# A change to a kernel

A Trainium2 kernel in Tile. Each change is traced through the code before it is run; then its result is given, and at the end why.

## The inputs

From the reference program:

~~~python
D_MODEL = 1024
BATCH = 1
SEQ = 512
DEPTH = 2
HEAD_DIM = 64
A_HEADS = 6
A_PATTERNS = ((128, 1), (512, 4), (2048, 16))
B_HEADS = 5
B_QK_DIM = 32
B_V_DIM = 64
C_HEADS = 5
C_Q_RANK = 192
C_KV_RANK = 128
C_NOPE_DIM = 64
C_ROPE_DIM = 32
C_V_DIM = 64
C_ROPE_THETA = 10000.0
ROPE_THETA = 500000.0
ROPE_FRACTION = 4
IN_COLS = (A_HEADS * HEAD_DIM, A_HEADS * HEAD_DIM, A_HEADS * HEAD_DIM,
           B_HEADS * 2 * B_QK_DIM, B_HEADS * 2 * B_QK_DIM, B_HEADS * B_V_DIM,
           C_Q_RANK, C_KV_RANK, C_ROPE_DIM)
IN_WIDTH = sum(IN_COLS)
MIX_WIDTH = A_HEADS * HEAD_DIM + B_HEADS * B_V_DIM + C_HEADS * C_V_DIM
N_EXPERTS = 16
CAPACITY_FACTOR = 2
EXPERT_FF = 1408
Q_BLOCK = 128
NORM_EPS = 1e-6
SUBLN_EPS = 1e-5
NEG_INF = -1e30
kernel_name = 'hybrid_dilated_diff_mla_ec_encoder'
_drawn_inputs = setup_inputs
def setup_inputs(seed: int = 0) -> dict:
    key = jax.random.key(seed)
    ks = jax.random.split(key, 24)
    f32 = jnp.float32
    def nrm(k, shape, fan_in):
        return jax.random.normal(k, shape, f32) * (fan_in ** -0.5)
    def gain(k, shape):
        return 1.0 + 0.02 * jax.random.normal(k, shape, f32)
    x = jax.random.normal(ks[0], (BATCH, SEQ, D_MODEL), f32)
    offsets = jax.random.randint(ks[1], (BATCH, 1), 0, 1024)
    positions = (jnp.arange(SEQ, dtype=jnp.int32)[None, :] + offsets).astype(jnp.int32)
    return {
        'x': x,
        'positions': positions,
        'attn_norm_g': gain(ks[2], (DEPTH, D_MODEL)),
        'w_in': nrm(ks[3], (DEPTH, D_MODEL, IN_WIDTH), D_MODEL),
        'lam_q1': 0.1 * jax.random.normal(ks[4], (DEPTH, B_QK_DIM), f32),
        'lam_k1': 0.1 * jax.random.normal(ks[5], (DEPTH, B_QK_DIM), f32),
        'lam_q2': 0.1 * jax.random.normal(ks[6], (DEPTH, B_QK_DIM), f32),
        'lam_k2': 0.1 * jax.random.normal(ks[7], (DEPTH, B_QK_DIM), f32),
        'diff_subln_g': gain(ks[8], (DEPTH, B_V_DIM)),
        'mla_q_norm_g': gain(ks[9], (DEPTH, C_Q_RANK)),
        'mla_w_uq': nrm(ks[10], (DEPTH, C_Q_RANK, C_HEADS * (C_NOPE_DIM + C_ROPE_DIM)), C_Q_RANK),
        'mla_kv_norm_g': gain(ks[11], (DEPTH, C_KV_RANK)),
        'mla_w_ukv': nrm(ks[12], (DEPTH, C_KV_RANK, C_HEADS * (C_NOPE_DIM + C_V_DIM)), C_KV_RANK),
        'dil_out_g': gain(ks[13], (DEPTH, A_HEADS * HEAD_DIM)),
        'mla_out_g': gain(ks[14], (DEPTH, C_HEADS * C_V_DIM)),
        'w_out': nrm(ks[15], (DEPTH, MIX_WIDTH, D_MODEL), MIX_WIDTH),
        'ffn_norm_g': gain(ks[16], (DEPTH, D_MODEL)),
        'w_router': nrm(ks[17], (DEPTH, D_MODEL, N_EXPERTS), D_MODEL),
        'w_gate': nrm(ks[18], (DEPTH, N_EXPERTS, D_MODEL, EXPERT_FF), D_MODEL),
        'w_up': nrm(ks[19], (DEPTH, N_EXPERTS, D_MODEL, EXPERT_FF), D_MODEL),
        'w_down': nrm(ks[20], (DEPTH, N_EXPERTS, EXPERT_FF, D_MODEL), EXPERT_FF),
        'final_norm_g': gain(ks[21], (D_MODEL,)),
    }
def setup_inputs(seed=0):
    import zlib
    import numpy as np
    out = dict(_drawn_inputs(seed))
    spreads = {}
    factors = {'lam_q1': 2.934,
     'lam_q2': 7.34,
     'lam_k2': 3.576,
     'diff_subln_g': 4.299,
     'mla_q_norm_g': 4.434,
     'mla_kv_norm_g': 2.698,
     'dil_out_g': 3.372,
     'mla_out_g': 3.927,
     'ffn_norm_g': 3.528,
     'final_norm_g': 2.776}
    for name, (base, spread) in spreads.items():
        noise = np.random.default_rng([zlib.crc32(name.encode()), seed]).standard_normal(out[name].shape)
        drawn = base * np.exp(spread * noise) if base else spread * noise
        out[name] = __import__('jax').numpy.asarray(drawn.astype(out[name].dtype))
    for name, factor in factors.items():
        out[name] = (out[name] * factor).astype(out[name].dtype)
    return out
~~~

## The kernel

This version passes the check below. Parts that the changes do not touch are left out, as marked.

~~~python
import math
from contextlib import ExitStack
import numpy as np
import concourse.bass as bass
import concourse.tile as tile
from concourse import mybir
from concourse.masks import make_identity
from concourse._compat import with_exitstack
F32 = mybir.dt.float32
F32R = mybir.dt.float32r
I32 = mybir.dt.int32
U32 = mybir.dt.uint32
AF = mybir.ActivationFunctionType
ALU = mybir.AluOpType
AX = mybir.AxisListType
PSUM = bass.MemoryType.PSUM
DRAM = bass.MemoryType.DRAM
P = 128
S = 512
D = 1024
L = 2
NT = S // P
KD = D // P
E = 16
FF = 1408
NJ = FF // P
CAP = 64
SLOT = 3072
RING = 3
EXTRA = 12
SEQ = "xxxxx0xxxx21hxxx"
TLAG = 2
W_AT = [59, 60, 62, 63, 64, 65, 67, 68]
FILL = {n: 2 for n in range(70, 80)}
SPAN = 2 * FF
LAG = 4
FIRST = 256
PB = 9
RB = 24
SA = 64 ** -0.5
SB = 32 ** -0.5
SC = 96 ** -0.5
BIG = 1.0e30
TWO_PI = 6.283185
INV_A = [1.0, 0.193922758102417, 0.03760603070259094, 0.00729266507551074, 0.001414213445968926,
         0.00027424818836152554, 5.3182957344688475e-05, 1.0313385246263351e-05]
INV_B = [1.0, 0.03760603070259094, 0.001414213445968926, 5.3182957344688475e-05]
INV_C = [1.0, 0.5623413324356079, 0.3162277638912201, 0.17782793939113617, 0.10000000149011612,
# ... lines 49 to 51 left out
SHUF_A = [i ^ 8 if i < 16 else i for i in range(32)]
SHUF_B = [i ^ 4 if i < 8 else i for i in range(32)]
SHUF_C = [i ^ 16 for i in range(32)]
PG_Q, PG_KV, PG_MIX, PG_LAM, PG_WR, PG_FFN, PG_N = 0, 2, 3, 11, 139, 267, 275
CN_INV, CN_MIXS, CN_MIXE, CN_BS, CN_REST, CN_N = 0, 1, 17, 81, 86, 89
ORDER = [6, 11, 7, 12, 8, 13, 9, 14, 10, 15, 0, 1, 2, 3, 4, 5]
def twelve_bits(v, n):
    out, rest = [], v
    for _ in range(n):
        m, e = math.frexp(rest)
        piece = math.ldexp(math.floor(m * 4096.0), e - 12)
        out.append(piece)
        rest -= piece
    return out
@with_exitstack
def body(ctx, tc, x_in, pos, w_in, w_uq, w_ukv, w_out, w_gate, w_up, w_down, gatt, gfin, params, consts, band, sel, out):
    nc = tc.nc
    cp = ctx.enter_context(tc.tile_pool(name="cp", bufs=1))
    ring = ctx.enter_context(tc.tile_pool(name="ring", bufs=1, reuse_waits="tile"))
    pp = ctx.enter_context(tc.tile_pool(name="pp", bufs=8, space=PSUM))
    dp = ctx.enter_context(tc.tile_pool(name="dp", bufs=1, space=DRAM))
    uid = [0]
    def nm(s):
        uid[0] += 1
        return f"{s}_{uid[0]}"
    def bank():
        return pp.tile([P, 512], F32, tag="ps", name=nm("ps"))
    state = {"extra": None}
    def slot(tag):
        return ring.tile([P, SLOT], F32, tag=tag, name=nm("slot"))
    def load(src, a, b):
        s = state["extra"]()
        v = s[:, : a * b].rearrange("p (a b) -> p a b", a=a)
        ins = nc.sync.dma_start(v, src)
        tc.keep_in_program_order(ins)
        return v
    cn = cp.tile([P, CN_N], F32, name="cn")
    x = cp.tile([P, NT, D], F32, name="x")
    gcol = cp.tile([P, L, KD], F32, name="gcol")
# ... lines 91 to 93 left out
    mhalf = cp.tile([P, 8], F32, name="mhalf")
    nc.vector.memset(mhalf, -0.5)
    ident = cp.tile([P, P], F32, name="ident")
    make_identity(nc, ident)
    ones = cp.tile([P, 1], F32, name="ones")
    nc.vector.memset(ones, 1.0)
    iota = cp.tile([P, P], F32, name="iota")
    tab_d = dp.tile([6, P, S], F32, name="tab_d")
    xs_d = [dp.tile([S, D], F32, name=f"xs_d{l}") for l in range(L)]
    bst_d = [dp.tile([P, 20, S], F32, name=f"bst_d{l}") for l in range(L)]
    ast_d = [dp.tile([6, P, 3, S], F32, name=f"ast_d{l}") for l in range(L)]
    def power(pool, v, n):
        r = pool.tile([P, 8], F32, tag="rr", bufs=RB, name=nm("r"))[:, :n]
        nc.gpsimd.tensor_tensor(r, v, mhalf[:, :n], op=ALU.pow)
        return r
    def row_rstd(pool, ss, n, eps):
        v = pool.tile([P, 8], F32, tag="rr", bufs=RB, name=nm("v"))[:, :1]
        nc.vector.tensor_scalar(v, ss, 1.0 / n, eps, op0=ALU.mult, op1=ALU.add)
        return power(pool, v, 1)
    def make_angles(pool):
        iota_i = pool.tile([P, S], I32, tag="P", bufs=PB, name="iota_i")[:, :P]
        nc.gpsimd.iota(iota_i, pattern=[[1, P]], base=0, channel_multiplier=0)
        nc.gpsimd.tensor_copy(iota, iota_i)
        sl = pool.tile([P, 6 * P], F32, tag="pt", bufs=4, name="sl")
        nc.sync.dma_start(sl, sel)
        w = [pool.tile([P, S], F32, tag="P", bufs=PB, name=f"tabw{i}").rearrange("p (a b) -> p a b", a=4) for i in range(2)]
# ... lines 120 to 124 left out
        V = nc.vector
        def frac(t):
            yield V.tensor_copy(ni, t)
            yield V.tensor_copy(nf, ni)
            yield V.tensor_sub(t, t, nf)
        def wrap(t):
            yield V.tensor_scalar(nf, t, 0.5, None, op0=ALU.is_gt)
            yield V.tensor_sub(t, t, nf)
            yield V.tensor_scalar(nf, t, -0.5, None, op0=ALU.is_lt)
            yield V.tensor_add(t, t, nf)
# ... lines 135 to 155 left out
        def sines():
            got = []
            for src, tag in ((f, "w0"), (u, "w1")):
                wide = pool.tile([P, S], F32, tag=tag, name=f"wide_{tag}")
                nc.gpsimd.memset(wide, 0.0)
                for t in range(NT):
                    q = slice(32 * t, 32 * t + 32)
                    nc.scalar.activation(wide[q, t * P : (t + 1) * P], src[q], AF.Sin, scale=TWO_PI)
                got.append(wide)
            return sl, got[0], got[1]
        return steps(), sines
    def make_tables(tabs, sl, cs, sn):
        for i in range(6):
            pt = bank()
            nc.tensor.matmul(pt, sl[:, i * P : (i + 1) * P], cs if i % 2 == 0 else sn, start=True, stop=True)
            q = slice(0, P) if i < 4 else slice(64, 96)
            if i % 2 == 0:
                nc.vector.tensor_scalar(tabs[i][q], pt[q], cn[q, CN_REST + i // 2 : CN_REST + i // 2 + 1], None, op0=ALU.add)
            else:
                nc.vector.tensor_copy(tabs[i][q], pt[q])
            nc.scalar.dma_start(tab_d[i, q], tabs[i][q])
    def attention(l, ap, wk, op):
        lam_init = 0.8 - 0.6 * math.exp(-0.3 * l)
        tab_c = ap.tile([P, 2, S], F32, name="tab_c")
        pg = ap.tile([P, PG_N], F32, name="pg")
        bandt = ap.tile([P, 896], F32, name="bandt")
        uq0 = ap.tile([P, 480], F32, name="uq0")
        uq1 = tab_c[0:64, 1, :480]
        ukv = ap.tile([P, 5, P], F32, name="ukv")
        rb = wk.tile([P, S], F32, tag="P", bufs=PB, name="rb")
        xh = op.tile([P, KD, S], F32R, tag="big", name="xh")
        xl = [wk.tile([P, 4, S], F32R, tag="st", bufs=4, name=nm("xl")) for _ in range(2)]
        def pump(n):
            for _ in range(n):
                next(steps, None)
# ... lines 191 to 203 left out
        def fetch():
            if len(loaded) < len(plan):
                c0, n, _ = plan[len(loaded)]
                v = slot(f"s{(len(loaded) + 2) % RING}")[:, : KD * n].rearrange("p (k f) -> p k f", k=KD)
                cuts = (0, 128, n) if not loaded else (0, n)
                for a, b in zip(cuts, cuts[1:]):
                    nc.sync.dma_start(v[:, :, a:b], w_in[l, :, c0 + a : c0 + b].rearrange("(k p) f -> p k f", p=P))
                loaded.append(v)
# ... lines 212 to 222 left out
        def weigh(i):
            if i < len(chunks):
                gi, cols, ks = chunks[i]
                for a, m in cols:
                    v = loaded[gi][:, ks[0] : ks[-1] + 1, a : a + m]
                    g = gcol[:, l, ks[0] : ks[-1] + 1].unsqueeze(2).to_broadcast([P, len(ks), m])
                    tc.keep_in_program_order(nc.gpsimd.tensor_tensor(v, v, g, op=ALU.mult))
        def split(i):
# ... lines 231 to 234 left out
            w = wk.tile([P, 2 * KD * P], F32R, tag="pt", bufs=4, name=nm("w"))[:, : 2 * len(ks) * n].rearrange("p (c k f) -> p c k f", c=2, k=len(ks))
# ... lines 236 to 243 left out
        def turn_x(t):
            for h in range(2):
                pt = bank()
                for k in range(4):
                    nc.tensor.transpose(pt[:, k * P : (k + 1) * P], x[:, t, (h * 4 + k) * P : (h * 4 + k + 1) * P], ident)
                pv = pt.rearrange("p (k s) -> p k s", k=4)
                hv = xh[:, h * 4 : h * 4 + 4, t * P : (t + 1) * P]
                nc.scalar.copy(hv, pv)
                nc.vector.tensor_tensor(xl[h][:, :, t * P : (t + 1) * P], pv, hv.bitcast(F32), op=ALU.subtract)
        def row_norms():
            ss = wk.tile([P, 8], F32, tag="rr", bufs=RB, name=nm("ss"))[:, :NT]
            for t in range(NT):
                junk = wk.tile([P, D], F32, tag="pt", bufs=4, name=nm("junk"))
                nc.scalar.activation(junk, x[:, t, :], AF.Square, accum_out=ss[:, t : t + 1])
            v = wk.tile([P, 8], F32, tag="rr", bufs=RB, name=nm("v"))[:, :NT]
            nc.vector.tensor_scalar(v, ss, 1.0 / D, 1e-6, op0=ALU.mult, op1=ALU.add)
            return power(wk, v, NT)
        def spread(r):
            b = bank()
            for t in range(NT):
                nc.tensor.matmul(b[:, t * P : (t + 1) * P], r[:, t : t + 1].to_broadcast([P, P]), ident, start=True, stop=True)
            nc.scalar.copy(rb, b)
# ... lines 266 to 277 left out
        def get_lam():
            lam4 = ap.tile([P, 2], F32, name="lam4")
            ljunk = ap.tile([P, 32], F32, name="ljunk")
            for i in range(2):
                a = PG_LAM + 64 * i
                tc.keep_in_program_order(nc.vector.tensor_mul(ljunk, pg[:, a : a + 32], pg[:, a + 32 : a + 64]))
                nc.vector.tensor_reduce(lam4[:, i : i + 1], ljunk, axis=AX.X, op=ALU.add)
            nc.scalar.activation(lam4, lam4, AF.Exp)
            nc.vector.tensor_sub(neglam, lam4[:, 1:2], lam4[:, 0:1])
            nc.vector.tensor_scalar(neglam, neglam, lam_init, None, op0=ALU.subtract)
            tc.keep_in_program_order(nc.vector.tensor_mul(mixg, pg[:, PG_MIX : PG_MIX + 8], cn[:, CN_MIXS + 8 * l : CN_MIXS + 8 * l + 8]))
        def rope(ps, dst, lo, hi, cos, sin, scale, shuf):
            raw = wk.tile([P, S], F32, tag="w0", name=nm("raw"))
            nc.vector.scalar_tensor_tensor(raw[lo:hi], ps, scale, rb[lo:hi], op0=ALU.mult, op1=ALU.mult)
            sw = wk.tile([P, S], F32, tag="w1", name=nm("sw"))
            nc.vector.stream_shuffle(sw[lo:hi], raw[lo:hi], shuf)
            rc = wk.tile([P, S], F32, tag="w2", name=nm("rc"))
            nc.gpsimd.tensor_tensor(rc[lo:hi], raw[lo:hi], cos[lo:hi], op=ALU.mult)
            nc.vector.tensor_tensor(sw[lo:hi], sw[lo:hi], sin[lo:hi], op=ALU.mult)
            nc.vector.tensor_tensor(dst, rc[lo:hi], sw[lo:hi], op=ALU.add)
        cqn2 = ap.tile([P, 2, S], F32, name="cqn")
        cqn = [cqn2[:, 0], tab_c[0:64, 0], cqn2[:, 1]]
        krope = ap.tile([P, 2, S], F32R, name="krope")
        vA = ap.tile([P, NT, 384], F32, name="vA")
        vB = ap.tile([P, NT, 320], F32, name="vB")
        vC = ap.tile([P, NT, 320], F32, name="vC")
        neglam = cp.tile([P, 1], F32, tag="neglam", name=nm("neglam"))
        mixg = cp.tile([P, KD], F32, tag="mixg", name=nm("mixg"))
        sq, cqr = {}, {}
        tabs = []
        def post_c(i, m):
            def go(b):
                n = min(m, 64) if i == 1 else m
                sq[i] = wk.tile([P, S], F32, tag="P", bufs=PB, name=nm("sq"))
                cqr[i] = wk.tile([P, S], F32, tag="P", bufs=PB, name=nm("cqr"))
                nc.vector.tensor_tensor(cqr[i][:n], b[:n], rb[:n], op=ALU.mult)
                nc.scalar.activation(sq[i][:n], cqr[i][:n], AF.Square)
                if i == 1:
                    roped = wk.tile([P, S], F32, tag="w3", name=nm("roped"))[64:96]
                    rope(b[64:96], roped, 64, 96, tabs[4], tabs[5], 1.0, SHUF_C)
                    nc.scalar.copy(krope[64:96, 0], roped)
                    nc.vector.tensor_tensor(krope[64:96, 1], roped, krope[64:96, 0].bitcast(F32), op=ALU.subtract)
            return go
        def c_sums():
            ps = bank()
            for t in range(NT):
                q = slice(t * P, (t + 1) * P)
                nc.tensor.matmul(ps[:, t : t + 1], sq[0][:, q], ones, start=True, stop=False)
                nc.tensor.matmul(ps[:, t : t + 1], sq[1][:64, q], ones[:64], start=False, stop=True)
                nc.tensor.matmul(ps[:, 4 + t : 5 + t], sq[2][:, q], ones, start=True, stop=True)
            v = wk.tile([P, 8], F32, tag="rr", bufs=RB, name=nm("v"))
            nc.vector.tensor_scalar(v[:, 0:4], ps[:, 0:4], 1.0 / 192, 1e-6, op0=ALU.mult, op1=ALU.add)
            nc.vector.tensor_scalar(v[:, 4:8], ps[:, 4:8], 1.0 / 128, 1e-6, op0=ALU.mult, op1=ALU.add)
            sq["r"] = power(wk, v, 8)
        def c_scale():
            for i0, i1, parts in ((0, 4, ((0, P, PG_Q), (1, 64, PG_Q + 1))), (4, 8, ((2, P, PG_KV),))):
                b = bank()
                for t in range(NT):
                    nc.tensor.matmul(b[:, t * P : (t + 1) * P], sq["r"][:, i0 + t : i0 + t + 1].to_broadcast([P, P]), ident, start=True, stop=True)
                for i, n, g in parts:
                    nc.vector.scalar_tensor_tensor(cqn[i][:n], cqr[i][:n], pg[:n, g : g + 1], b[:n], op0=ALU.mult, op1=ALU.mult)
        def c_values():
            for t in range(NT):
                pv = bank()
                nc.tensor.matmul(pv[:, :320].rearrange("p (h c) -> p h c", h=5), cqn[2][:, t * P : (t + 1) * P], ukv[:, :, 64:128], start=True, stop=True)
                nc.scalar.copy(vC[:, t, :], pv[:, :320])
        def halves(roped):
            hi = wk.tile([P, S], F32R, tag="P", bufs=PB, name=nm("hi"))
            lo = wk.tile([P, S], F32R, tag="P", bufs=PB, name=nm("lo"))
            nc.scalar.copy(hi, roped)
            nc.vector.tensor_tensor(lo, roped, hi.bitcast(F32), op=ALU.subtract)
            return hi.bitcast(F32), lo.bitcast(F32)
        def post_b(j):
            def go(b):
                roped = wk.tile([P, S], F32, tag="w3", name=nm("roped"))
                rope(b, roped, 0, P, tabs[2], tabs[3], cn[:, CN_BS + j : CN_BS + j + 1], SHUF_B)
                hi, lo = halves(roped)
                for r0, r1 in ((0, P),) if j != 2 else ((0, 64), (64, P)):
                    m0, m1 = 4 * j + r0 // 32, 4 * j + r1 // 32
                    for c, part in enumerate((hi, lo, hi, lo) if m0 < 10 else (hi, hi, lo, lo)):
                        nc.sync.dma_start(bst_d[l][32 * c : 32 * c + 32, m0:m1, :].rearrange("r m s -> m r s"), part[r0:r1])
            return go
        def post_a(j):
            def go(b):
                roped = wk.tile([P, S], F32, tag="w3", name=nm("roped"))
                rope(b, roped, 0, P, tabs[0], tabs[1], -SA if j < 3 else 1.0, SHUF_A)
                for c, part in enumerate(halves(roped)):
                    for i in range(2) if j > 2 else (c,):
                        h = 2 * (j % 3)
                        nc.sync.dma_start(ast_d[l][h : h + 2, 64 * i : 64 * i + 64, 0 if j < 3 else 1 + c, :], part)
            return go
        events = {}
        def at(step, order, fn):
            events.setdefault(step, []).append((order, len(events.get(step, ())), fn))
        def head_A(h):
            st = []
            def prep(n):
                s = wk.tile([P, 4, S], F32R, tag="st", bufs=4, name=nm("sa"))
                nc.gpsimd.dma_start(s[:, 0:3, :], ast_d[l][h])
                st.append(s)
            def score(ps, t, m):
                for c in range(2):
                    nc.tensor.matmul(ps, st[0][:, 0, t * P : (t + 1) * P], st[0][:, 1 + c, :], start=(c == 0), stop=(c == 1))
            return prep, score, True, 1, vA[:, :, h * 64 : h * 64 + 64]
        def head_B(h):
            st = []
            def prep(n):
                s = wk.tile([P, 4, S], F32R, tag="st", bufs=4, name=nm("st"))
                nc.gpsimd.dma_start(s.rearrange("p (c a) s -> p c (a s)", c=2), bst_d[l].rearrange("p (c a) s -> p c (a s)", c=2)[:, :, 2 * h * S : (2 * h + 2) * S])
                st.append(s)
            def score(ps, t, m):
                nc.tensor.matmul(ps, st[0][:, m, t * P : (t + 1) * P], st[0][:, 2 + m, :], start=True, stop=True)
            return prep, score, False, 2, vB[:, :, h * 64 : h * 64 + 64]
        def head_C(h):
            qk = []
            def prep(n):
                keep = {}
                def stack():
                    qk.append(wk.tile([P, 4, S], F32R, tag="st", bufs=4, name=nm("sc")))
                    nc.gpsimd.dma_start(qk[0][64:96, 2:4], krope[64:96].bitcast(F32))
                def up():
                    bq, bk = bank(), bank()
                    nc.tensor.matmul(bq[0:96], uq0[:, h * 96 : h * 96 + 96], cqn[0], start=True, stop=False)
                    nc.tensor.matmul(bq[0:96], uq1[:, h * 96 : h * 96 + 96], cqn[1], start=False, stop=True)
                    nc.tensor.matmul(bk[0:64], ukv[:, h, 0:64], cqn[2], start=True, stop=True)
                    keep["bq"], keep["k"] = bq, bk
                def out_q():
                    keep["q"] = q = wk.tile([P, S], F32, tag="w2", name=nm("q"))
                    nc.scalar.activation(q[0:96], keep["bq"][0:96], AF.Copy, scale=-SC)
                def hold_k():
                    kr = wk.tile([P, S], F32, tag="w3", name=nm("kr"))
                    nc.scalar.copy(kr[0:64], keep["k"][0:64])
                    keep["k"] = kr
                def out_k():
                    nc.scalar.copy(qk[0][0:64, 2], keep["k"][0:64])
                    nc.vector.tensor_tensor(qk[0][0:64, 3], keep["k"][0:64], qk[0][0:64, 2].bitcast(F32), op=ALU.subtract)
                V = nc.vector if n <= 0 else nc.gpsimd
                def turn_q():
                    keep["sw"] = sw = wk.tile([P, S], F32, tag="w1", name=nm("sw"))
                    nc.vector.stream_shuffle(sw[64:96], keep["q"][64:96], SHUF_C)
                    nc.gpsimd.tensor_tensor(keep["q"][64:96], keep["q"][64:96], tab_c[64:96, 0], op=ALU.mult)
                def mul_q():
                    V.tensor_tensor(keep["sw"][64:96], keep["sw"][64:96], tab_c[64:96, 1], op=ALU.mult)
                def add_q():
                    V.tensor_tensor(keep["q"][64:96], keep["q"][64:96], keep["sw"][64:96], op=ALU.add)
                def split_q():
                    nc.scalar.copy(qk[0][0:96, 0], keep["q"][0:96])
                    V.tensor_tensor(qk[0][0:96, 1], keep["q"][0:96], qk[0][0:96, 0].bitcast(F32), op=ALU.subtract)
# ... lines 426 to 432 left out
            def score(ps, t, m):
                s = qk[0]
                for n, (i, j) in enumerate(((0, 2), (1, 2), (0, 3))):
                    nc.tensor.matmul(ps, s[:96, i, t * P : (t + 1) * P], s[:96, j], start=(n == 0), stop=(n == 2))
# ... lines 437 to 442 left out
        def small():
            return wk.tile([P, 8], F32, tag="rr", bufs=RB, name=nm("sm"))
        def least(ps, mn, t):
            if t is None:
                nc.vector.tensor_reduce(mn, ps, axis=AX.X, op=ALU.min)
            else:
                o0 = 384 - t * P
                nc.vector.tensor_tensor_reduce(out=ps, in0=ps, in1=bandt[:, o0 : o0 + S], scale=1.0, scalar=3.0e38, op0=ALU.add, op1=ALU.min, accum_out=mn)
        def expo(ps, mn, lcol):
            e = wk.tile([P, S], F32, tag="P", bufs=PB, name=nm("P"))
            nc.scalar.activation(e, ps, AF.Exp, bias=mn, scale=-1.0, accum_out=lcol)
            return e
# ... lines 455 to 457 left out
            def scores():
                for m in range(maps):
                    ps.append(bank())
                    score(ps[m], t, m)
            def maxima():
                for m in range(maps):
                    mn.append(small()[:, :1])
                    least(ps[m], mn[m], t if masked else None)
            def exps():
                if maps == 2:
                    ls.append(small()[:, :1])
                for m in range(maps):
                    es.append(expo(ps[m], mn[m], ls[m]))
                keep[n] = es[0]
            def mix():
                nc.vector.reciprocal(ls[1], ls[1])
                nc.vector.scalar_tensor_tensor(ls[1], ls[1], neglam, lcol, op0=ALU.mult, op1=ALU.mult)
                nc.vector.scalar_tensor_tensor(es[0], es[1], ls[1], es[0], op0=ALU.mult, op1=ALU.add)
# ... lines 476 to 482 left out
        def turn(n):
            m, i, t = units[n]
            e, pt = ent.pop(n), pairs[m][0][i]
            b = bank()
            for kc in range(NT):
                nc.tensor.transpose(b[:, kc * P : (kc + 1) * P], e[:, kc * P : (kc + 1) * P], ident)
            def evac():
                bv = b.rearrange("p (k s) -> p k s", k=NT)
                dv = pt[:, :, t * P : (t + 1) * P]
                if True:
                    nc.scalar.copy(dv, bv)
                else:
                    nc.vector.tensor_copy(dv, bv)
            at(n + LAG + 1, 1, evac)
        def values(m, s):
            pts, lp = pairs[m]
# ... lines 499 to 503 left out
            def copy():
                keep["o"] = oc = wk.tile([P, S], F32, tag="w3", name=nm("oc"))
                nc.scalar.copy(oc, o)
                keep["l"] = l2 = wk.tile([P, 8], F32, tag="lp", bufs=4, name=nm("l2"))
                nc.vector.tensor_mul(l2, lp, lp)
                nc.vector.tensor_mul(l2, l2, cn[:, CN_MIXE + 8 * m : CN_MIXE + 8 * m + 8])
            def back():
                keep["t"] = tk = bank()
                for t in range(NT):
                    nc.tensor.transpose(tk[:, t * P : (t + 1) * P], keep["o"][:, t * P : (t + 1) * P], ident)
            def square():
                keep["q"] = sq_ = wk.tile([P, S], F32, tag="w0", name=nm("sq"))
                nc.scalar.activation(sq_, keep["t"], AF.Square)
            def total():
                ss = wk.tile([P, 8], F32, tag="lp", bufs=4, name=nm("ss"))
                nc.vector.tensor_reduce(ss, keep["q"].rearrange("p (g c) -> p g c", c=64), axis=AX.X, op=ALU.add)
                nc.vector.scalar_tensor_tensor(ss, ss, 1.0 / 64, keep["l"], op0=ALU.mult, op1=ALU.add)
                keep["r"] = r = wk.tile([P, 8], F32, tag="lp", bufs=4, name=nm("r"))
                nc.gpsimd.tensor_tensor(r, ss, mhalf, op=ALU.pow)
            def scale():
                keep["y"] = y = wk.tile([P, S], F32, tag="w0", name=nm("y"))
                nc.vector.tensor_tensor(y.rearrange("p (g c) -> p g c", c=64), keep["t"].rearrange("p (g c) -> p g c", c=64), keep["r"].unsqueeze(2).to_broadcast([P, 8, 64]), op=ALU.mult)
            def forth():
                keep["b"] = b = bank()
                for t in range(NT):
                    nc.tensor.transpose(b[:, t * P : (t + 1) * P], keep["y"][:, t * P : (t + 1) * P], ident)
            def place():
                if m >= 6:
                    ol.append(wk.tile([P, S], F32R, tag="w1", name=nm("ol")))
                nc.scalar.activation(oh[:, m, :], keep["b"], AF.Copy, scale=mixg[:, m : m + 1])
                nc.vector.scalar_tensor_tensor(ol[m], keep["b"], mixg[:, m : m + 1], oh[:, m, :].bitcast(F32), op0=ALU.mult, op1=ALU.subtract)
            for d, o_, fn in ((1, 2, copy), (2, 6, back), (3, 2, square), (4, 2, total), (6, 2, scale), (7, 6, forth), (8, 2, place)):
                at(s + d, o_, fn)
        for pos, h in enumerate(ORDER):
            first = 8 * (pos // 2)
            n = -3 if pos == 0 else max(8, first - 7) if h < 11 else 0 if pos == 3 else first - 6
            at(n, -1, lambda pos=pos, n=n: heads[pos][0](n))
        def start(n):
            m, i, t = units[n]
            if m not in pairs:
                pairs[m] = [wk.tile([P, NT, S], F32, tag="pt", bufs=4, name=nm("pt")) for _ in range(2)], wk.tile([P, 8], F32, tag="lq", bufs=3, name=nm("lq"))
            _, score, masked, maps, _ = heads[2 * m + i]
            unit(n, score, masked, pairs[m][1][:, 2 * t + i : 2 * t + i + 1], maps, ent)
        last = len(units)
        def step(n):
            if 0 <= n < last:
                start(n)
            if 0 <= n - LAG < last:
                at(n, 4, lambda n=n: turn(n - LAG))
                if units[n - LAG][1:] == (1, NT - 1):
                    at(n + 2, 6, lambda n=n: values(units[n - LAG][0], n + 2))
            while events.get(n):
                events[n].sort(key=lambda q: q[:2])
                events[n].pop(0)[2]()
            events.pop(n, None)
        hooks = {4: c_sums, 5: get_lam, 6: c_scale, 7: c_values}
        hooks.update({i: lambda i=i: step(i - feature_major) for i in range(8, feature_major)})
        pump(100)
        held = []
        for i in range(len(chunks)):
            w, m = ready
            if i < feature_major:
                b = bank()
                passes = ((0, lambda k: xh[:, k, :]), (0, lambda k: xl[k // 4][:, k % 4, :]), (1, lambda k: xh[:, k, :]))
                order = [(j, k) for j in range(3) for k in range(KD)] if i == 0 else [(j, k) for k in range(KD) for j in range(3)]
                for n, (j, k) in enumerate(order):
                    nc.tensor.matmul(b[:m], w[:, passes[j][0], k, :m], passes[j][1](k), start=(n == 0), stop=(n == 3 * KD - 1))
            else:
                ks = chunks[i][2]
                if ks[0] == 0:
                    acc = [bank() for _ in range(NT)]
                for kk, k in enumerate(ks):
                    for t in range(NT):
                        q = slice(t * P, (t + 1) * P)
                        for j, (c, xs) in enumerate(((0, xh[:, k, q]), (1, xh[:, k, q]), (0, xl[k // 4][:, k % 4, q]))):
                            nc.tensor.matmul(acc[t][:, :m], xs, w[:, c, kk, :], start=(k == 0 and j == 0), stop=(k == KD - 1 and j == 2))
                    if kk == 0:
                        step(i - feature_major)
            if i + 1 < len(chunks):
                ready = split(i + 1)
            if i == 2:
                tab_ab = wk.tile([P, 4, S], F32, tag="pt", bufs=4, name="tab_ab")
# ... lines 586 to 592 left out
            if i < feature_major:
                held.append((posts[i], b))
                if i == 1:
                    spread(rstd)
                if i > 0:
                    for fn, b in held:
                        fn(b)
                    held = []
            elif ks[-1] == KD - 1:
                dst = vB if chunks[i][0] == 5 else vA
                for t in range(NT):
# ... lines 604 to 606 left out
        oh = op.tile([P, KD, S], F32R, tag="big", name="oh")
        raw, wh, wl = {}, {}, {}
        def fetch_out(k0, k1, v):
            for j in range(2):
                h, step_ = ORDER[2 * k0 + j], ORDER[2 * k0 + 2 + j] - ORDER[2 * k0 + j] if k1 > k0 + 1 else 1
                src = w_out[l].rearrange("(h r) d -> r h d", r=64)[:, h : h + (k1 - k0 - 1) * step_ + 1 : step_, :]
                nc.sync.dma_start(v[64 * j : 64 * j + 64], src)
            for k in range(k0, k1):
                raw[k] = v[:, k - k0, :]
        va = slot("s0")[:, : 3 * D].rearrange("p (k f) -> p k f", k=3)
        vb = slot("s1")[:, : 3 * D].rearrange("p (k f) -> p k f", k=3)
        fetch_out(0, 3, va)
        fetch_out(3, 5, vb[:, 0:2])
        fetch_out(5, 6, vb[:, 2:3])
        vc = ring.tile([P, 6, S], F32R, tag="s2", name=nm("ol"))
        ol = [vc[:, m, :] for m in range(6)]
        def split_w(k):
            if k == 6:
                v = ring.tile([P, 3, D], F32R, tag="s1", name=nm("w6"))
                wh[6], wl[6], wh[7] = ([v[:, i, h * S : h * S + S] for h in range(2)] for i in range(3))
            elif k == 7:
                wl[7] = [wk.tile([P, S], F32R, tag="w2", name=nm("wl")) for h in range(2)]
            else:
                v = wk.tile([P, 2, D], F32R, tag="pt" if k in (2, 3) else "st", bufs=4, name=nm("w"))
                wh[k], wl[k] = ([v[:, i, h * S : h * S + S] for h in range(2)] for i in range(2))
                nc.scalar.copy(v[:, 0, :], raw[k])
                nc.vector.tensor_tensor(v[:, 1, :], raw[k], v[:, 0, :].bitcast(F32), op=ALU.subtract)
                return
            for h in range(2):
                part = raw[k][:, h * S : h * S + S]
                nc.scalar.copy(wh[k][h], part)
                nc.vector.tensor_tensor(wl[k][h], part, wh[k][h].bitcast(F32), op=ALU.subtract)
        for k in range(KD):
            at(W_AT[k], 7, lambda k=k: split_w(k))
        at(W_AT[2], 8, lambda: fetch_out(6, 8, slot("s0")[:, : 2 * D].rearrange("p (k f) -> p k f", k=2)))
        blocks = {}
        def product(t):
            if t not in blocks:
                blocks[t] = [0, bank(), bank()]
            i = blocks[t][0]
            blocks[t][0] += 1
            k = i if t < 2 else (0, 1, 4, 5, 2, 3, 6, 7)[i]
            q = slice(t * P, (t + 1) * P)
            hi, lo = oh[:, k, q], ol[k][:, q]
            for j, (o, w) in enumerate(((hi, wh[k]), (hi, wl[k]), (lo, wh[k]))):
                for h in range(2):
                    nc.tensor.matmul(blocks[t][1 + h], o, w[h], start=(i == 0 and j == 0), stop=(i == KD - 1 and j == 2))
        def residual(t):
            for h in range(2):
                xv = x[:, t, h * 512 : h * 512 + 512]
                nc.vector.tensor_tensor(xv, blocks[t][1 + h], xv, op=ALU.add)
        def project(t):
            product(t)
            if blocks[t][0] == KD:
                residual(t)
            return blocks[t][0] < KD
        n = len(chunks) - feature_major
        while n < last or any(k >= n for k in events):
            for _ in range(FILL.get(n, 0)):
                t = next((t for t in range(2) if blocks.get(t, [0])[0] < KD - 1), None)
                if t is not None:
                    product(t)
            step(n)
            n += 1
        return project
    for l in range(L):
        with ExitStack() as es:
            ap = es.enter_context(tc.tile_pool(name=f"at{l}", bufs=1, reuse_waits="tile"))
            wk = es.enter_context(tc.tile_pool(name=f"wk{l}", bufs=2, reuse_waits="tile"))
            op = es.enter_context(tc.tile_pool(name=f"op{l}", bufs=1, side="right", reuse_waits="tile"))
            project = attention(l, ap, wk, op)
            spots = {}
            def spot(tag, shape, n, name, dtype=F32):
                if tag not in spots or spots[tag][1] + n > spots[tag][2]:
                    size = 2048 if tag == "pt" else S
                    spots[tag] = [wk.tile([P, size], F32, tag=tag, **({"bufs": 4} if tag == "pt" else {}), name=nm(name)), 0, size]
                v, o, _ = spots[tag]
                spots[tag][1] += n
                v = v[: shape[0], o : o + n]
                if dtype != F32:
                    v = v.bitcast(dtype)
                return v if len(shape) == 2 else v.rearrange("p (a b) -> p a b", a=shape[1])
            pg = cp.tile([P, 136], F32, tag="pgf", name=nm("pgf"))
            nc.scalar.dma_start(pg, params[l, :, PG_WR : PG_WR + 136])
            gf = pg[:, 128:136]
            wr = pg[:, 0:128].rearrange("p (k e) -> p k e", k=KD)
            nc.vector.tensor_tensor(wr, wr, gf.unsqueeze(2).to_broadcast([P, KD, E]), op=ALU.mult)
            rows_f = cp.tile([P, 16], F32, tag="rows_f", bufs=2, name=nm("rows_f"))
            rows_u = cp.tile([P, 8], U32, tag="rows_u", bufs=2, name=nm("rows_u"))
            size = (FIRST, S - FIRST)
            aff = [spot("w0", [E, n], n, "aff") for n in size]
            spare = [spot("w0", [E, n], n, "spare") for n in size]
            vals = [spot("w3", [E, CAP], CAP, "vals") for _ in range(2)]
            idx = [spot("w3", [E, CAP], CAP, "idx", U32) for _ in range(2)]
            junk = [spot("pt", [P, S], S, "junk") for _ in range(2)]
            xTs = [spot("pt", [P, 4, P], S, "xT") for _ in range(2)]
            xss = [spot("pt", [P, D], D, "xs") for _ in range(2)]
            xTs.append(spot("w3", [P, 4, P], S, "xT"))
            turns = {"xT": 0, "junk": 0}
            def rr():
                return wk.tile([P, 8], F32, tag="rr", bufs=RB, name=nm("rr"))[:, :1]
            ss, pl, rs = {}, {}, {}
            def square(t, h):
                if h == 0:
                    ss[t] = wk.tile([P, 8], F32, tag="rr", bufs=RB, name=nm("ss"))[:, :2]
                nc.scalar.activation(junk[h], x[:, t, h * S : (h + 1) * S], AF.Square, accum_out=ss[t][:, h : h + 1])
            def stats(t):
                v, r = rr(), rr()
                nc.vector.tensor_add(v, ss[t][:, 0:1], ss[t][:, 1:2])
                nc.vector.tensor_scalar(v, v, 1.0 / D, 1e-6, op0=ALU.mult, op1=ALU.add)
                nc.gpsimd.tensor_tensor(r, v, mhalf[:, :1], op=ALU.pow)
                rs[t] = r
            def save(t):
                xs = xss[t % 2]
                nc.scalar.activation(xs, x[:, t, :], AF.Copy, scale=rs[t])
                nc.gpsimd.dma_start(xs_d[l][t * P : (t + 1) * P, :], xs)
            def logits(t, h):
# ... lines 724 to 729 left out
                def go():
                    if h == 0:
                        pl[t] = bank()
                    for k in range(4):
                        kk = 4 * h + k
                        nc.tensor.matmul(pl[t][:, :E], xT[:, k, :], wr[:, kk, :], start=(kk == 0), stop=(kk == KD - 1))
                return go
            def choose(t):
# ... lines 738 to 740 left out
                a = wk.tile([P, E], F32, tag="a", bufs=2, name=nm("a"))
                asum = rr()
                nc.scalar.activation(a, pl[t][:, :E], AF.Exp, bias=mx, scale=rs[t], accum_out=asum)
                nc.vector.reciprocal(asum, asum)
                nc.vector.tensor_scalar(a, a, asum, None, op0=ALU.mult)
                def go():
                    pa = bank()
                    nc.tensor.transpose(pa[:E, :P], a, ident)
                    g, o = (0, t * P) if t * P < FIRST else (1, t * P - FIRST)
                    nc.vector.tensor_copy(aff[g][:, o : o + P], pa[:E, :P])
                return go
            def best(h):
                for i in range(8):
                    o = (i if h == 0 else 7 - i) * 8
                    v8 = vals[h][:, o : o + 8]
                    src, dst = (aff, spare)[i % 2][h], (spare, aff)[i % 2][h]
                    nc.vector.max(v8, src)
                    if i < 7:
                        nc.vector.match_replace(dst, v8, src, -1.0)
                    nc.vector.max_index(idx[h][:, o : o + 8], v8, src)
            go = {}
            def turn_x(t, h):
                go[t, h] = logits(t, h)
            def add_up(t):
                go.pop((t, 0))()
                go.pop((t, 1))()
                go[t] = choose(t)
                save(t)
            def settle(t):
                go.pop(t)()
                if (t + 1) * P == FIRST:
                    best(0)
            def hook(t):
                return [lambda: turn_x(t, 0)], [lambda: turn_x(t, 1), lambda: stats(t)], [lambda: add_up(t)], [lambda: settle(t)]
            def squares(t):
                for h in range(2):
                    square(t, h)
            a0, a1, a2 = hook(0), hook(1), hook(2)
            for t in range(2):
                while project(t):
                    pass
                squares(t)
            between = {0: a0[0], 2: a0[1], 4: a0[2], 5: a1[0], 7: a0[3] + a1[1], 9: a1[2], 11: a1[3], 17 - TLAG: a2[0], 19 - TLAG: a2[1], 20 - TLAG: a2[2]}
            for i, t in enumerate([2] * TLAG + [2, 3] * (KD - TLAG) + [3] * TLAG):
                for fn in between.pop(i, ()):
                    fn()
                if not project(t):
                    squares(t)
            for i in sorted(between):
                for fn in between[i]:
                    fn()
            t = NT - 1
            turn_x(t, 0)
            settle(t - 1)
            turn_x(t, 1)
            stats(t)
            add_up(t)
            settle(t)
            best(1)
            ia = spot("w3", [E, CAP], CAP, "ia")
# ... lines 801 to 808 left out
            nc.vector.tensor_max(vb, vals[0], vb)
            nc.vector.tensor_scalar(ib, ib, float(FIRST), None, op0=ALU.add)
            nc.vector.tensor_sub(ia, ia, ib)
            nc.vector.tensor_mul(ia, ia, first)
# ... lines 813 to 820 left out
        with tc.tile_pool(name=f"fx{l}", bufs=1, reuse_waits="tile") as fx, tc.tile_pool(name=f"fw{l}", bufs=2, side="right", reuse_waits="tile") as fw:
            hold = {"n": 0, "x": 0}
            def wide():
                return fw.tile([P, SPAN], F32, tag="hx", bufs=1, name=nm("hx"))
            def extra():
                n = hold["n"]
                hold["n"] += 1
                kind = SEQ[n] if n < len(SEQ) else SEQ.replace("h", "")[(n - len(SEQ)) % (len(SEQ) - 1)]
                if kind == "h":
                    return wide()
                if kind in "012":
                    return slot("s" + kind)
                i = hold["x"] % EXTRA
                hold["x"] += 1
                return fx.tile([P, SPAN], F32, tag=f"xslot{i}", name=nm("xslot"))
            state["extra"] = extra
            def gather(p):
                xg = fw.tile([P, D], F32, tag="xy", bufs=1, name=nm("xg"))
                nc.gpsimd.indirect_dma_start(out=xg, out_offset=None, in_=xs_d[l], in_offset=bass.IndirectOffsetOnAxis(ap=rows_u[:, p : p + 1], axis=0))
                return xg
            def tokens(p, xg):
                xe = fw.tile([P, KD, P], F32, tag="xe", bufs=1, name=nm("xe"))
                for h in range(2):
                    b = bank()
                    for k in range(4):
                        nc.tensor.transpose(b[:, k * P : (k + 1) * P], xg[:, (h * 4 + k) * P : (h * 4 + k + 1) * P], ident)
                    nc.vector.tensor_tensor(xe[:, h * 4 : h * 4 + 4, :], b.rearrange("p (k s) -> p k s", k=4), gf[:, h * 4 : h * 4 + 4].unsqueeze(2).to_broadcast([P, 4, P]), op=ALU.mult)
                oh = fw.tile([P, S], F32R, tag="oh", bufs=1, name=nm("oh"))
                for t in range(NT):
                    nc.vector.tensor_scalar(oh[:, t * P : (t + 1) * P], iota, float(t * P), rows_f[:, p : p + 1], op0=ALU.add, op1=ALU.is_equal)
                return xe, oh
            def scatter(oh, y):
                for t in range(NT):
                    for h in range(2):
                        b = bank()
                        nc.tensor.matmul(b, oh[:, t * P : (t + 1) * P].bitcast(F32), y[:, h * 512 : h * 512 + 512], start=True, stop=True)
                        xv = x[:, t, h * 512 : h * 512 + 512]
                        nc.vector.tensor_tensor(xv, b, xv, op=ALU.add)
# ... lines 859 to 862 left out
            for p in range(8):
# ... lines 864 to 907 left out
                if p < 7:
                    y = fw.tile([P, D], F32, tag="xy", bufs=1, name=nm("y"))
# ... lines 910 to 919 left out
            def last_scatter(t):
                for h in range(2):
                    b = bank()
                    for part in (yh, yl):
                        nc.tensor.matmul(b, oh[:, t * P : (t + 1) * P], part[:, h * 512 : h * 512 + 512], start=(part is yh), stop=(part is yl))
                    xv = x[:, t, h * 512 : h * 512 + 512]
                    nc.vector.tensor_tensor(xv, b, xv, op=ALU.add)
# ... lines 927 to 929 left out
            else:
# ... lines 931 to 934 left out
                rs = cp.tile([P, 3, NT], F32, name="rs")
                def scale_out(t):
                    nc.vector.scalar_tensor_tensor(outs[t], x[:, t, :], rs[:, 2, t : t + 1], gt, op0=ALU.mult, op1=ALU.mult)
                    (nc.sync if t % 2 == 0 else nc.scalar).dma_start(out[t * P : (t + 1) * P, :], outs[t])
# ... lines 939 to 947 left out
def shape_constants():
# ... lines 949 to 952 left out
    head = np.repeat(ORDER, 64)
# ... lines 954 to 975 left out
    return consts, band, np.tile(sel.reshape(32, 6 * P), (4, 1))
_INS = ["x", "positions", "w_in", "mla_w_uq", "mla_w_ukv", "w_out", "w_gate", "w_up", "w_down", "gatt", "gfin", "params", "consts", "band", "sel"]
# ... lines 978 to 999 left out
def kernel(**inputs):
# ... lines 1001 to 1005 left out
    for name in _INS:
        v = np.ascontiguousarray(got[name])
        arrays[f"in_{name}_dram"] = v
        args.append(nc.dram_tensor(f"in_{name}_dram", v.shape, mybir.dt.from_np(v.dtype), kind="ExternalInput").ap())
    args.append(nc.dram_tensor("out_0_dram", (S, D), F32, kind="ExternalOutput").ap())
# ... lines 1011 to 1015 left out
~~~

## The check

Each version is built for the chip and then run in the instruction-level simulator with its race detector on. The run must end, and the outputs must be finite and agree with the reference within bounds. A version can fail by a data race, a semaphore race, a deadlock, NaN or inf, wrong values, a read of memory that it has not written, or a refusal by the build. The simulator fills memory that was never written with NaN and refuses most reads of bytes that still belong to an earlier tile. Tile gives a tile its slot at its first write; tiles of one tag take their slots in the order in which the code first writes them, while other ready work may be reordered; a deadlock over slots is found when the kernel is built. The race detector takes semaphore waits and drains, with what follows from them, as order. Queue order serves between TensorE's matmuls and transposes, except in the row-tile case below; on another engine it does not order a compute instruction's write after an earlier compute instruction's read, whatever the distance. It also counts as data races, when nothing orders them, two engines on one PSUM bank and 32-partition quadrant, reads included; two matmuls from different row tiles of one tiling mode into one bank and quadrant; and two Pool instructions in which different Q7 cores both read or both write the same 16 partitions, the cores being counted from each operand's start partition. A wait on an engine's compute instruction covers its earlier compute instructions. Most reads of SBUF or PSUM bytes last written under another tensor's name are refused, padding included.

## Change 1, to the kernel above

~~~diff
--- before.py
+++ after.py
@@ -28,13 +28,14 @@
 SLOT = 3072
 RING = 3
 EXTRA = 12
-SEQ = "xxxxx0xxxx21hxxx"
-TLAG = 2
-W_AT = [59, 60, 62, 63, 64, 65, 67, 68]
-FILL = {n: 2 for n in range(70, 80)}
+SEQ = "xxxxxxxxx201hxxx"
+HOOKS = [0, 4, 8, 10, 13, 16, 19, 24, 25, 27, 29, 31]
+EARLY_END = 14
+W_AT = [62, 63, 63, 64, 65, 66, 67, 68]
+FILL = {n: 2 for n in range(70, 78)}
 SPAN = 2 * FF
 LAG = 4
-FIRST = 256
+FIRST = 384
 PB = 9
 RB = 24
 SA = 64 ** -0.5
@@ -528,8 +529,6 @@
                 for t in range(NT):
                     nc.tensor.transpose(b[:, t * P : (t + 1) * P], keep["y"][:, t * P : (t + 1) * P], ident)
             def place():
-                if m >= 6:
-                    ol.append(wk.tile([P, S], F32R, tag="w1", name=nm("ol")))
                 nc.scalar.activation(oh[:, m, :], keep["b"], AF.Copy, scale=mixg[:, m : m + 1])
                 nc.vector.scalar_tensor_tensor(ol[m], keep["b"], mixg[:, m : m + 1], oh[:, m, :].bitcast(F32), op0=ALU.mult, op1=ALU.subtract)
             for d, o_, fn in ((1, 2, copy), (2, 6, back), (3, 2, square), (4, 2, total), (6, 2, scale), (7, 6, forth), (8, 2, place)):
@@ -620,61 +619,71 @@
         fetch_out(5, 6, vb[:, 2:3])
         vc = ring.tile([P, 6, S], F32R, tag="s2", name=nm("ol"))
         ol = [vc[:, m, :] for m in range(6)]
+        def cut(v):
+            return [v[:, h * S : h * S + S] for h in range(2)]
+        def fetch_late():
+            for k, tag in ((6, "w2"), (7, "w1")):
+                v = [wk.tile([P, S], F32, tag=tag, name=nm("raw")) for h in range(2)]
+                for h in range(2):
+                    for j in range(2):
+                        head = ORDER[2 * k + j]
+                        nc.sync.dma_start(v[h][64 * j : 64 * j + 64], w_out[l, 64 * head : 64 * head + 64, h * S : h * S + S])
+                raw[k] = v
         def split_w(k):
-            if k == 6:
-                v = ring.tile([P, 3, D], F32R, tag="s1", name=nm("w6"))
-                wh[6], wl[6], wh[7] = ([v[:, i, h * S : h * S + S] for h in range(2)] for i in range(3))
-            elif k == 7:
-                wl[7] = [wk.tile([P, S], F32R, tag="w2", name=nm("wl")) for h in range(2)]
-            else:
-                v = wk.tile([P, 2, D], F32R, tag="pt" if k in (2, 3) else "st", bufs=4, name=nm("w"))
-                wh[k], wl[k] = ([v[:, i, h * S : h * S + S] for h in range(2)] for i in range(2))
-                nc.scalar.copy(v[:, 0, :], raw[k])
-                nc.vector.tensor_tensor(v[:, 1, :], raw[k], v[:, 0, :].bitcast(F32), op=ALU.subtract)
-                return
-            for h in range(2):
-                part = raw[k][:, h * S : h * S + S]
-                nc.scalar.copy(wh[k][h], part)
-                nc.vector.tensor_tensor(wl[k][h], part, wh[k][h].bitcast(F32), op=ALU.subtract)
+            if k % 2 == 0:
+                lo = wk.tile([P, 2, D], F32R, tag="st", bufs=4, name=nm("wl"))
+                wl.update({k + i: lo[:, i] for i in range(2)})
+                if k < 4:
+                    hi = wk.tile([P, 2, D], F32R, tag="pt", bufs=4, name=nm("wh"))
+                    wh.update({k + i: hi[:, i] for i in range(2)})
+            if k == 4:
+                hi = ring.tile([P, 3, D], F32R, tag="s0", name=nm("wh"))
+                wh.update({k + i: hi[:, i] for i in range(3)})
+            if k == 7:
+                v = ring.tile([P, 3 * D], F32R, tag="s1", name=nm("wh"))
+                wh[7] = v[:, 0:D]
+                ol.extend(v[:, D + i * S : D + i * S + S] for i in range(2))
+            for src, hi, lo in [(raw[k], wh[k], wl[k])] if k < 6 else zip(raw[k], cut(wh[k]), cut(wl[k])):
+                nc.scalar.copy(hi, src)
+                nc.vector.tensor_tensor(lo, src, hi.bitcast(F32), op=ALU.subtract)
         for k in range(KD):
             at(W_AT[k], 7, lambda k=k: split_w(k))
-        at(W_AT[2], 8, lambda: fetch_out(6, 8, slot("s0")[:, : 2 * D].rearrange("p (k f) -> p k f", k=2)))
+        at(48, 7, fetch_late)
         blocks = {}
-        def product(t):
+        def product(t, k, parts="abc"):
             if t not in blocks:
                 blocks[t] = [0, bank(), bank()]
-            i = blocks[t][0]
-            blocks[t][0] += 1
-            k = i if t < 2 else (0, 1, 4, 5, 2, 3, 6, 7)[i]
             q = slice(t * P, (t + 1) * P)
             hi, lo = oh[:, k, q], ol[k][:, q]
-            for j, (o, w) in enumerate(((hi, wh[k]), (hi, wl[k]), (lo, wh[k]))):
+            for part in parts:
+                o, w = {"a": (hi, wl[k]), "b": (hi, wh[k]), "c": (lo, wh[k])}[part]
+                i = blocks[t][0]
+                blocks[t][0] += 1
                 for h in range(2):
-                    nc.tensor.matmul(blocks[t][1 + h], o, w[h], start=(i == 0 and j == 0), stop=(i == KD - 1 and j == 2))
+                    nc.tensor.matmul(blocks[t][1 + h], o, w[:, h * S : h * S + S], start=(i == 0), stop=(i == 3 * KD - 1))
+            if blocks[t][0] == 3 * KD:
+                residual(t)
         def residual(t):
             for h in range(2):
                 xv = x[:, t, h * 512 : h * 512 + 512]
                 nc.vector.tensor_tensor(xv, blocks[t][1 + h], xv, op=ALU.add)
-        def project(t):
-            product(t)
-            if blocks[t][0] == KD:
-                residual(t)
-            return blocks[t][0] < KD
+        early = [(t, k) for t in range(2) for k in range(KD)]
+        early.remove((0, KD - 1))
+        early.insert(EARLY_END, (0, KD - 1))
         n = len(chunks) - feature_major
         while n < last or any(k >= n for k in events):
             for _ in range(FILL.get(n, 0)):
-                t = next((t for t in range(2) if blocks.get(t, [0])[0] < KD - 1), None)
-                if t is not None:
-                    product(t)
+                if early:
+                    product(*early.pop(0))
             step(n)
             n += 1
-        return project
+        return product, early
     for l in range(L):
         with ExitStack() as es:
             ap = es.enter_context(tc.tile_pool(name=f"at{l}", bufs=1, reuse_waits="tile"))
             wk = es.enter_context(tc.tile_pool(name=f"wk{l}", bufs=2, reuse_waits="tile"))
             op = es.enter_context(tc.tile_pool(name=f"op{l}", bufs=1, side="right", reuse_waits="tile"))
-            project = attention(l, ap, wk, op)
+            product, early = attention(l, ap, wk, op)
             spots = {}
             def spot(tag, shape, n, name, dtype=F32):
                 if tag not in spots or spots[tag][1] + n > spots[tag][2]:
@@ -776,22 +785,22 @@
                 for h in range(2):
                     square(t, h)
             a0, a1, a2 = hook(0), hook(1), hook(2)
+            for t, k in early:
+                product(t, k)
             for t in range(2):
-                while project(t):
-                    pass
                 squares(t)
-            between = {0: a0[0], 2: a0[1], 4: a0[2], 5: a1[0], 7: a0[3] + a1[1], 9: a1[2], 11: a1[3], 17 - TLAG: a2[0], 19 - TLAG: a2[1], 20 - TLAG: a2[2]}
-            for i, t in enumerate([2] * TLAG + [2, 3] * (KD - TLAG) + [3] * TLAG):
+            todo = [(t, k, "a") for t in (2, 3) for k in range(KD)] + [(t, k, "bc") for t in (2, 3) for k in range(KD)]
+            between = dict(zip(HOOKS, (a0[0], a0[1], a0[2], a1[0], a0[3] + a1[1], a1[2], a1[3], [lambda: squares(2)], a2[0], a2[1], a2[2], a2[3])))
+            for i, (t, k, parts) in enumerate(todo):
                 for fn in between.pop(i, ()):
                     fn()
-                if not project(t):
-                    squares(t)
+                product(t, k, parts)
+            squares(3)
             for i in sorted(between):
                 for fn in between[i]:
                     fn()
             t = NT - 1
             turn_x(t, 0)
-            settle(t - 1)
             turn_x(t, 1)
             stats(t)
             add_up(t)
~~~

### Trace

1. The diff, in order.
 - Constants: `SEQ` (fetch order over xslots, `s0`, `s2`, `s1`, `hx`), `HOOKS`, `EARLY_END = 14`, `W_AT`, `FILL` over `range(70, 78)`, `FIRST = 384`.
 - `place`: no longer allocates `ol[6]` and `ol[7]` in tag `w1`.
 - `fetch_late` at step 48: raw rows k=6,7 into tags `w2` and `w1`, two [128,512] tiles each.
 - `split_w`: low halves in `st` pairs, high halves in `pt` pairs, then ring `s0` (k=4,5,6) and ring `s1` (k=7, `ol[6]`, `ol[7]`).
 - `product`: takes (t, k, parts), counts 24 parts per t, calls `residual` itself.
 - `early` list and its use in the fill loop.
 - Final sequence: leftovers of `early`, `todo` in parts "a" and "bc", squares and hooks; `settle(t - 1)` moves into `between`.

2. Step times. There are 16 heads of 4 tiles, and `first = 8 * (pos // 2)` gives 8 units per pair, so pair m has units 8m to 8m+7 and `last` is 64. Unit u is turned at step u+4. When that unit is `(1, NT - 1)`, `at(n + 2, 6, ... values(..., n + 2))` runs values at u+6. In `values`, `(8, 2, place)` gives `place` at u+14. Pair 0: unit 7, values at 13, place at 21. Pair 6: unit 55, values at 61, place at 69. Pair 7: unit 63, values at 69, place at 77.

3. Do `w1` and `w2` still have users when `fetch_late` takes both buffers at 48? Head C uses them in `prep`; the last C head is h=15 at pos 9, n = 32-6 = 26, and its printed users are `q` and `sw`. The exact stage steps in `prep` are left out, but the head scores from unit 33, so those tiles are finished before 48. The new tiles are read at 67 (k=6) and 68 (k=7). All partitions are written: j=0 and j=1 cover 0–63 and 64–127. Closed.

4. `st`: low tiles at steps 62 (k=0), 63 (k=2), 65 (k=4) and 67 (k=6). The last head A tiles are prepared at 33, 33, 41, 41, 49, 49. Tiles for units 48–55 are free by 62 and 63; those for units 56–63 have their scores issued by 63, so 65 and 67 find them done. [P,2,1024] equals [P,4,512] in bytes. No cycle here.

5. `pt`: high tiles at 62 and 63. Pair 6's tiles are read by values at 61 (its matmul lines are left out); pair 7's are being written from 61. Two high tiles plus the two spot tiles (junk with xT, xs) make four afterwards. This fits the four buffers.

6. Ring. `va` in `s0` holds k=0,1,2, read at 62, 63, 63; the new `s0` tile is first written at 65. `vb` in `s1` holds k=3,4,5, read at 64, 65, 66; the new `s1` tile is first written at 68. The size 3·1024 = 3072 equals `SLOT`. Step 63 has k=1 then k=2 in registration order, and k=1 uses the dictionaries filled at 62. At 68 `ol` grows to 8 entries; `place` for m=6 needs `ol[6]` at 69. Order is right.

7. Operands: `nc.scalar.copy` and the vector subtract read and write SBUF, outputs F32R as before. `product` moves 512 columns into one PSUM bank per half, which the Trainium skill's PSUM page gives as the limit for one matmul. `start` is at i=0 and `stop` at i=23, and 8 values of k times 3 parts is 24. Legal.

8. `early` by hand. The list begins (0,0)…(0,7),(1,0)…(1,7). After removing (0,7) there are 15; inserting at 14 gives indices 0–6 = (0,0..6), 7–13 = (1,0..6), 14 = (0,7), 15 = (1,7). The fill takes two per step, before `step(n)`: 70: 0,1; 73: (0,6),(1,0); 76: 12,13, i.e. (1,5),(1,6); 77: 14,15, i.e. (0,7),(1,7). Does (0,6) at 73 have its data? `place` for m=6 ran at 69, and `wh[6]`, `wl[6]` came at 67. Yes.

9. Do (0,7) and (1,7) have theirs? They need `oh[:, 7]` and `ol[7]`. Both are written only by `place` for m=7, an event of step 77. The loop is
 `for _ in range(FILL.get(n, 0)): if early: product(*early.pop(0))`, then `step(n)`.
 At n=77, `events[77]` holds `place`, so the loop runs; `FILL[77]` is 2 because `range(70, 78)` includes 77. So `product(0, 7)` and `product(1, 7)` are traced before `place`. The earlier code guarded with `< KD - 1`, limiting these t to k≤6; that guard is removed.

10. Could Tile order the write first? Dependencies follow the program's order of accesses: the matmul reads `oh[:, 7, q]`, then `place` writes it, which is a write after a read. The matmul therefore runs before the write. `oh` took its slot at `place` of m=0 (step 21), and only columns m=0..6 are written by then. In tag `big`, bufs=1, column 7 still holds `xh` bytes. `ol[7]` is columns 1536–2047 of the `s1` tile, where only `wh[7]` (0–1023) and `ol[6]` (1024–1535) are written; the rest holds old `vb` bytes. Both reads are of another tile's data, on every schedule.

11. Remaining places. After the loop `early` is empty, so the leftovers loop does nothing. `todo` gives each of t=2,3 eight "a" and eight "bc" entries, 24 parts. HOOKS run 0 to 31 over 32 entries: squares(2) at 24 follows t=2's last "bc" at index 23, and a2[3] at 31 runs `settle(2)`, where 3·128 = 384 = `FIRST` starts `best(0)`. `aff` tiles 384 + 128 = 512 fit one `w0` spot. The merge lines are partly left out (801 to 808) and are not judged.

12. Forecast: slots, shapes and counts hold. The certain fault is met in the first layer at step 77: matmuls read `oh[:, 7]` and `ol[7]` before `place(7)` writes them, while those bytes belong to `xh` and `vb`. A refusal of that read comes before any wrong value could reach the output.

Verdict before the run: it reads memory that it has not written, or goes out of bounds (chance of passing: 4 in 100).

### Result

The version read memory that it had not written, or went out of bounds.

~~~text
RuntimeError: Attempt to read data for sbuf tensor oh_1357 (id: 189) accessed memory that's potentially conflicting with
  - xh_106 (line 187, id: 19)
~~~

## Trying a fix

Trace steps 9 and 10 found this: `oh_1357` is the product's operand, and `xh_106` is the earlier tile of tag `big` whose column 7 survives. The repair must place both k=7 products after `place`; ending `FILL` at 76 leaves exactly those two for the leftovers loop.

~~~diff
--- before.py
+++ after.py
@@ -33,5 +33,5 @@
 EARLY_END = 14
 W_AT = [62, 63, 63, 64, 65, 66, 67, 68]
-FILL = {n: 2 for n in range(70, 78)}
+FILL = {n: 2 for n in range(70, 77)}
 SPAN = 2 * FF
 LAG = 4
~~~

Steps 70 to 76 pop 14 entries, all with k up to 6. The pairs (0, 7) and (1, 7) then follow step 77, where `place` writes `oh[:, 7]` and `ol[7]`. Each block still reaches 24 parts before `squares`. No tile or bank is added. What remains is a second fault behind the first: slot order in the router with `FIRST = 384`, or the left-out merge lines. Passing is likelier than not. Chance of passing: 77 in 100.

The patched version passed the check.

The run confirms that both k=7 products have their operands once they follow `place`, and that the new slot order and `FIRST = 384` pass the check; the patched version was not run on a chip. The patch cures the fault. It moves the two fill products of step 77 to the leftovers loop. `if early:` still has no guard of its own: a longer `FILL` or another order of `early` would need a recount.

## Why change 1 failed

The deciding rule, that bytes still belonging to an earlier tile may not be read, comes from the check and its refusal. Before the change, `< KD - 1` kept the fill loop to k up to 6, however many steps `FILL` covered. A chip would be harmed too (not run): by the code the matmul would multiply leftover projection input into tokens 0 to 255.

The trace in hindsight. The forecast was right. Steps 8 to 10 decided it, and they hold: the fill counts, the step of `place` for m=7, and the fill loop's place ahead of `step(n)`. Step 1 lists `s0` before `s2`, which is the old order: the new `SEQ` takes `s2`, then `s0`, then `s1`. The verdict does not rest on it. The early read of `ol[7]`, also named in step 10, was not reached by the failing run; the patched version moves it after `place` as well. Steps 3 to 5 rested partly on the left-out lines of `prep`, `unit` and `values`; the patched version bears out that the slots hold.

To carry over. When a change replaces a guard such as `< KD - 1` by a hand-ordered work list, pop the list step by step and compare each entry's step, and its place within that step, with the event that writes its operands.
